# A change to a kernel

A Trainium2 kernel in Tile for eight cores. Each change is traced through the code before it is run; then its result is given, and at the end why.

## The inputs

From the reference program:

~~~python
D_MODEL = 2048
BATCH = 1
SEQ = 512
DEPTH = 1
CHUNK = 64
ATT_HEADS = 16
ATT_KV_HEADS = 4
ATT_GROUP = ATT_HEADS // ATT_KV_HEADS
ATT_HEAD_DIM = 64
ATT_Q_WIDTH = ATT_HEADS * ATT_HEAD_DIM
ATT_KV_WIDTH = ATT_KV_HEADS * ATT_HEAD_DIM
WINDOW = 128
WINDOW_CHUNKS = WINDOW // CHUNK
HG_HEADS = 8
HG_KEY_DIM = 128
HG_VAL_DIM = 128
HG_K_WIDTH = HG_HEADS * HG_KEY_DIM
HG_V_WIDTH = HG_HEADS * HG_VAL_DIM
D_FF = 5504
CONV_WIDTH = 3
N_MOD = 6
EPS = 1e-6
IN_SPLIT_SIZES = (ATT_Q_WIDTH, ATT_KV_WIDTH, ATT_KV_WIDTH, HG_K_WIDTH, HG_K_WIDTH, HG_V_WIDTH, HG_V_WIDTH, D_MODEL, D_MODEL)
IN_WIDTH = ATT_Q_WIDTH + 2 * ATT_KV_WIDTH + 2 * HG_K_WIDTH + 2 * HG_V_WIDTH + 2 * D_MODEL
kernel_name = 'hybrid_swa_sink_hgrn2_convffn_block'
_drawn_inputs = setup_float32
def setup_float32(seed: int = 0) -> dict:
    key = jax.random.key(0)
    ks = jax.random.split(key, 20)
    f32 = jnp.float32
    def dense(k, shape, fan_in):
        return jax.random.normal(k, shape, f32) * fan_in ** -0.5
    def gain(k, shape):
        return 1.0 + 0.02 * jax.random.normal(k, shape, f32)
    return {
        'x': jax.random.normal(ks[0], (BATCH, SEQ, D_MODEL), f32),
        'c': jax.random.normal(ks[1], (BATCH, D_MODEL), f32),
        'w_mod': dense(ks[2], (DEPTH, D_MODEL, N_MOD * D_MODEL), D_MODEL),
        'b_mod': 0.02 * jax.random.normal(ks[3], (DEPTH, N_MOD * D_MODEL), f32),
        'pre_mix_norm': gain(ks[4], (DEPTH, D_MODEL)),
        'w_in': dense(ks[5], (DEPTH, D_MODEL, IN_WIDTH), D_MODEL),
        'attn_sinks': jax.random.normal(ks[6], (DEPTH, ATT_HEADS), f32),
        'hg_lower_bounds': 0.1 * jax.random.normal(ks[7], (DEPTH + 1, HG_K_WIDTH), f32),
        'hg_out_norm': gain(ks[8], (DEPTH, HG_V_WIDTH)),
        'w_branch_a': dense(ks[9], (DEPTH, ATT_Q_WIDTH, D_MODEL), ATT_Q_WIDTH),
        'w_branch_b': dense(ks[10], (DEPTH, HG_V_WIDTH, D_MODEL), HG_V_WIDTH),
        'w_out': dense(ks[11], (DEPTH, D_MODEL, D_MODEL), D_MODEL),
        'post_mix_norm': gain(ks[12], (DEPTH, D_MODEL)),
        'pre_ffn_norm': gain(ks[13], (DEPTH, D_MODEL)),
        'w_ffn_up': dense(ks[14], (DEPTH, D_MODEL, 2 * D_FF), D_MODEL),
        'ffn_conv_w': dense(ks[15], (DEPTH, CONV_WIDTH, D_FF), CONV_WIDTH),
        'ffn_conv_b': 0.02 * jax.random.normal(ks[16], (DEPTH, D_FF), f32),
        'w_ffn_down': dense(ks[17], (DEPTH, D_FF, D_MODEL), D_FF),
        'post_ffn_norm': gain(ks[18], (DEPTH, D_MODEL)),
    }
def setup_float32(seed=0):
    import zlib
    import numpy as np
    out = dict(_drawn_inputs(seed))
    spreads = {}
    factors = {'pre_mix_norm': 4.715,
     'hg_lower_bounds': 8.0,
     'hg_out_norm': 6.868,
     'post_mix_norm': 5.176,
     'pre_ffn_norm': 13.019,
     'ffn_conv_b': 44.198,
     'post_ffn_norm': 71.17}
    for name, (base, spread) in spreads.items():
        noise = np.random.default_rng([zlib.crc32(name.encode()), seed]).standard_normal(out[name].shape)
        drawn = base * np.exp(spread * noise) if base else spread * noise
        out[name] = jnp.asarray(drawn.astype(out[name].dtype))
    for name, factor in factors.items():
        out[name] = (out[name] * factor).astype(out[name].dtype)
    return out
def setup_inputs():
    return {k: jnp.asarray(v).astype(jnp.bfloat16) for k, v in setup_float32(0).items()}
~~~

## The kernel

This version passes the check below.

~~~python
import contextlib
import numpy as np
import concourse.bass as bass
from concourse import mybir
BF = mybir.dt.bfloat16
F32 = mybir.dt.float32
U16 = mybir.dt.uint16
I32 = mybir.dt.int32
A = mybir.AluOpType
AF = mybir.ActivationFunctionType
AX = mybir.AxisListType
G8 = [list(range(8))]
C8 = ("core_a", "core_b", "hbm")
EPS = 1e-6
D = 2048
T = 512
def input_shard_spec():
    return {
        "x": (None, None, C8),
        "pre_mix_norm": (None, C8),
        "post_mix_norm": (None, C8),
        "pre_ffn_norm": (None, C8),
        "post_ffn_norm": (None, C8),
        "attn_sinks": (None, C8),
        "hg_lower_bounds": (None, C8),
        "hg_out_norm": (None, C8),
        "w_branch_a": (None, None, C8),
        "w_branch_b": (None, None, C8),
        "w_out": (None, None, C8),
        "ffn_conv_w": (None, None, C8),
        "ffn_conv_b": (None, C8),
        "w_ffn_down": (None, None, C8),
    }
LEVELS = (64, 32, 16, 8, 4, 2, 1)
def constant_table():
    p = np.arange(128)[:, None]
    f = np.arange(128)[None, :]
    ident = (p == f)
    dist = np.abs(64 + (p % 64) - f)
    scan = np.tile(f != 0, (128, 4))
    masks = [ident] + [((p // (2 * h)) == (f // (2 * h))) & (p % (2 * h) < h) & (f % (2 * h) >= h) for h in LEVELS]
    return np.concatenate([m.astype(np.float32) for m in [ident, dist, scan, *masks]], axis=1)
def slope_table():
    head = 2 * np.arange(8)[None, :] + np.arange(128)[:, None] // 64
    return np.exp2(-8.0 * (head + 1) / 16).astype(np.float32)
def kernel(tc, ins, outs):
    nc = tc.nc
    import ml_dtypes
    V, S, P, PE, SY = nc.vector, nc.scalar, nc.gpsimd, nc.tensor, nc.sync
    out = outs[0][0]
    table = nc.inline_tensor(constant_table().astype(ml_dtypes.bfloat16), name="ctab")
    slopes = nc.inline_tensor(slope_table(), name="slopetab")
    pid = SY.partition_id()
    gpid = P.partition_id()
    with tc.sbuf_pool(name="sb", bufs=1) as sb, tc.psum_pool(name="ps", bufs=1) as ps, contextlib.ExitStack() as stack:
        pools = [sb]
        def t(shape, dt, name, tag=None, bufs=None, pool=None):
            kw = {}
            if tag:
                kw["tag"] = tag
            if bufs:
                kw["bufs"] = bufs
            return (pool or pools[-1]).tile(shape, dt, name=name, **kw)
        def phase(name):
            if len(pools) > 1:
                pools.pop()
                stack.close()
            pools.append(stack.enter_context(tc.sbuf_pool(name=name, bufs=1, reuse_waits="tile")))
        def acc(name, shape=(128, 512), dt=F32):
            return ps.tile(list(shape), dt, name=name, tag="acc", bufs=3)
        def mm(name, shape=(128, 512), dt=F32):
            return ps.tile(list(shape), dt, name=name, tag="mm", bufs=3)
        def tr(name, shape, dt=BF):
            return ps.tile(list(shape), dt, name=name, tag="tr", bufs=2)
        loads = []
        def follow(later, earlier, sync):
            kind = mybir.DependencyClass.Sync if sync else mybir.DependencyClass.NoSync
            tc.add_manual_dep(later.ins, earlier.ins.name, mybir.DependencyInfo(kind, mybir.DependencyReason.DATA), reason="order by hand")
        def load(dst, src, after=None, parts=1):
            n = dst.shape[1] // parts
            for i in range(parts):
                d = SY.dma_start(out=dst[:, i * n : i * n + n], in_=src[:, i * n : i * n + n])
                for one in loads[-2:-1] + [after] * (after is not None):
                    follow(d, one, True)
                loads.append(d)
        def table_set(name, after):
            p = S.preload_act_table_set(name)
            if after is not None:
                follow(p, after, False)
            return p
        first_set = table_set("natural_log_exp_and_others", None)
        xs = t([128, 4, 256], BF, "xs")
        SY.dma_start(out=xs[:], in_=ins["x"][0].rearrange("(a p) d -> p a d", p=128))
        ct = t([128, 128 + 128 + 512 + 8 * 128], BF, "ct")
        c16 = t([16, 128], BF, "c16")
        S.dma_start(out=c16[:], in_=ins["c"][0].rearrange("(k p) -> k p", p=128))
        S.dma_start(out=ct[:, 0:128], in_=table[:, 0:128])
        rows = t([10, 256], BF, "rows")
        P.dma_start(out=rows[0:6, :], in_=ins["b_mod"][0].rearrange("(m n) -> m n", m=6)[:, bass.ds(gpid * 256, 256)])
        for i, n in enumerate(["pre_mix_norm", "post_mix_norm", "pre_ffn_norm", "post_ffn_norm"]):
            P.dma_start(out=rows[6 + i : 7 + i, :], in_=ins[n][0:1, :])
        ident = ct[:, 0:128]
        dist = ct[:, 128:256]
        scanm = ct[:, 256:768]
        masks = [ct[:, 768 + 128 * i : 896 + 128 * i] for i in range(8)]
        epst = t([128, 1], F32, "epst")
        V.memset(epst[:], EPS)
        def rsqrt(dst, src, scale):
            S.activation(out=dst, in_=src, func=AF.Ln, scale=scale, bias=epst[:])
            return S.activation(out=dst, in_=dst, func=AF.Exp, scale=-0.5)
        wmod = ins["w_mod"][0].rearrange("(h k p) (m n) -> p h k m n", p=128, m=6, h=2)
        wms = {}
        def load_mod(m, after=None):
            for h in range(2):
                w = t([128, 8, 256], BF, "wm%d_%d" % (m, h), tag="wm", bufs=4, pool=sb)
                load(w[:], wmod[:, h, :, m, bass.ds(pid * 256, 256)], after)
                wms[m, h] = w
        load_mod(1)
        load_mod(0)
        win = ins["w_in"][0].rearrange("(k p) n -> p k n", p=128)
        wis = {}
        def load_in(name, cols, after=None):
            w = t([128, 16, sum(n for n, _ in cols)], BF, "w_" + name, tag="w_" + name, pool=sb)
            o = 0
            for n, col in cols:
                load(w[:, :, o : o + n], win[:, :, bass.ds(col, n)], after, 2 if n > 64 else 1)
                o += n
            wis[name] = w
        load_in("ga", [(256, pid * 256 + 5632)])
        hT = [t([128, 8, T], BF, "hT%d" % j, tag="D%d" % j) for j in range(2)]
        oaG = t([128, 8, T], BF, "oaG", tag="E0")
        obG = t([128, 2, 8, 256], BF, "obG", tag="E1")
        mgG = [t([128, 2, 8, 256], BF, "mgG%d" % i) for i in range(2)]
        sxg = t([128, 8, 4], F32, "sxg")
        sg = [t([128, 8, 6], F32, "sg%d" % i) for i in range(2)]
        sc_all = t([128, 2, 4, 128], F32, "sc", tag="x1")
        gts = [t([128, T], BF, "gt%d" % i) for i in range(4)]
        mod1 = t([128, 2, 2], F32, "mod1")
        mod2 = t([128, 4, 2], F32, "mod2")
        uv = t([128, 2, 2], F32, "uv")
        a2 = t([128, 2], F32, "a2")
        eg = t([128, T], F32, "eg", tag="ub")
        cv = t([128, 6, 4], F32, "cv")
        ssx = t([128, 4], F32, "ssx")
        rx = t([128, 4], F32, "rx")
        wba = t([128, 8, 256], BF, "wba", tag="wba")
        wbb = t([128, 8, 256], BF, "wbb", tag="wbb")
        wo = t([128, 16, 256], BF, "wo", tag="wo")
        wuA = t([128, 16, 752], BF, "wuA")
        wuB = t([128, 16, 256], BF, "wuB")
        V.memset(wuA[:, :, 304:320], 0.0)
        pa = t([128, 8, 128], BF, "pa", tag="actT")
        fg = [t([128, 8], F32, "fg%d" % a) for a in range(4)]
        one = contextlib.ExitStack()
        opened_now = [None]
        def ready_after(trigger):
            for sig in opened_now[0].barrier_signals:
                kind = mybir.DependencyInfo(mybir.DependencyClass.NoSync, mybir.DependencyReason.DATA)
                tc.add_manual_dep(sig, trigger.ins.name, kind, reason="order by hand")
        def opened(outs_, sems, stream=None):
            cc = one.enter_context(tc.collective(replica_groups=G8, shared_outs=outs_, sems=sems, stream=stream))
            free = list(cc.sems)
            opened_now[0] = cc
            def exchange(dst, src, pat, **kw):
                sem = free.pop(0)
                inc = cc.remote_dma_broadcast_einops(dst, src, remote_sem=sem, repeat=pat, **kw)
                cc.wait_inc(sem, inc, acquire=[dst])
                return cc.last_trigger
            return exchange
        exchange = opened([sxg[:]], 36)
        ssp = t([128, 4], F32, "ssp")
        jx = t([128, 256], BF, "jx", tag="xj")
        for a in range(4):
            V.scalar_tensor_tensor(out=jx[:], in0=xs[:, a, :], scalar=1.0, in1=xs[:, a, :], op0=A.mult, op1=A.mult, accum_out=ssp[:, a : a + 1])
        exchange(sxg[:], ssp[:], "R p f -> S p R f")
        one.close()
        exchange = opened([hT[0][:], hT[1][:], oaG[:], obG[:], mgG[0][:]], 7)
        ce = t([16, 128], F32, "ce")
        S.activation(out=ce[:], in_=c16[:], func=AF.Exp, scale=-1.0)
        V.tensor_scalar(out=ce[:], in0=ce[:], scalar1=1.0, scalar2=None, op0=A.add)
        V.reciprocal(out=ce[:], in_=ce[:])
        cs = t([16, 128], BF, "cs")
        V.tensor_tensor(out=cs[:], in0=ce[:], in1=c16[:], op=A.mult)
        pc = tr("pc", [128, 16])
        PE.transpose(pc[:], cs[:], ident[0:16, 0:16])
        cT = t([128, 16], BF, "cT")
        V.tensor_copy(out=cT[:], in_=pc[:])
        pv = tr("pv", [128, 2, 10])
        for j in range(2):
            PE.transpose(pv[:, j, :], rows[:, 128 * j : 128 * j + 128], ident[0:10, 0:10])
        vec = t([128, 2, 10], F32, "vec")
        V.tensor_copy(out=vec[:], in_=pv[:])
        def modulation(m, dst, after=None, after_v=None):
            pm = tr("pm", (128, 2, 2), F32)
            for h in range(2):
                for j in range(2):
                    for k in range(8):
                        one_ = PE.matmul(pm[:, h, j : j + 1], wms[m, h][:, k, 128 * j : 128 * j + 128], cT[:, 8 * h + k : 8 * h + k + 1], start=k == 0, stop=k == 7)
                        if after is not None:
                            follow(one_, after, False)
            add = V.tensor_tensor(out=dst, in0=pm[:, 0, :], in1=vec[:, :, m], op=A.add)
            if after_v is not None:
                follow(add, after_v, False)
            V.tensor_tensor(out=dst, in0=dst, in1=pm[:, 1, :], op=A.add)
        V.tensor_reduce(out=ssx[:], in_=sxg[:].rearrange("p r f -> p f r"), axis=AX.X, op=A.add)
        rsqrt(rx[:], ssx[:], 1.0 / D)
        px = [mm("px%d" % j) for j in range(2)]
        for a in range(4):
            dg = t([128, 128], BF, "dg", bufs=2)
            V.tensor_scalar(out=dg[:], in0=ident, scalar1=rx[:, a : a + 1], scalar2=None, op0=A.mult)
            for j in range(2):
                PE.matmul(px[j][:, a * 128 : a * 128 + 128], xs[:, a, 128 * j : 128 * j + 128], dg[:], start=True, stop=True)
        modulation(1, mod1[:, 1, :])
        modulation(0, mod1[:, 0, :])
        V.scalar_tensor_tensor(out=mod1[:, 1, :], in0=mod1[:, 1, :], scalar=1.0, in1=vec[:, :, 6], op0=A.add, op1=A.mult)
        hown = [t([128, T], BF, "hown%d" % j, tag="ho%d" % j) for j in range(2)]
        S.activation(out=hown[0][:], in_=px[0][:], func=AF.Identity, scale=mod1[:, 1, 0:1], bias=mod1[:, 0, 0:1])
        hready = V.tensor_scalar(out=hown[1][:], in0=px[1][:], scalar1=mod1[:, 1, 1:2], scalar2=mod1[:, 0, 1:2], op0=A.mult, op1=A.add)
        for j in range(2):
            exchange(hT[j][:], hown[j][:], "R p f -> S p R f")
        load_in("f", [(128, pid * 128 + 1536)], hready)
        load_in("q", [(128, pid * 128 + 2560)])
        load_in("kv", [(64, (pid >> 1) * 64 + 1024), (64, (pid >> 1) * 64 + 1280)])
        load_in("a", [(128, pid * 128)])
        load_in("i", [(128, pid * 128 + 3584)])
        load_in("g", [(128, pid * 128 + 4608)])
        load_in("gb", [(256, pid * 256 + 7680)])
        load_mod(2)
        load(wba[:], ins["w_branch_a"][0].rearrange("(k p) n -> p k n", p=128))
        load(wbb[:], ins["w_branch_b"][0].rearrange("(k p) n -> p k n", p=128))
        load_mod(4)
        load(wo[:], ins["w_out"][0].rearrange("(k p) n -> p k n", p=128), parts=2)
        wup = ins["w_ffn_up"][0].rearrange("(k p) (c n) -> p k c n", p=128, c=2)
        load(wuA[:, :, 0:304], wup[:, :, 0, bass.ds(pid * 688, 304)], None, 2)
        proj_start = []
        def project(name, o, lo=0, n=T):
            a = acc("z" + name)
            for j in range(2):
                for r in range(8):
                    ins_ = PE.matmul(a[:, 0:n], wis[name][:, 2 * r + j, o : o + 128], hT[j][:, r, lo : lo + n], start=j + r == 0, stop=j + r == 8)
                    proj_start.append(ins_)
            return a[:, 0:n]
        def exp_neg(dst, z, after=None):
            S.activation(out=dst, in_=z, func=AF.Exp, scale=-1.0)
            clamp = V.tensor_scalar(out=dst, in0=dst, scalar1=2.0**60, scalar2=None, op0=A.min)
            if after is not None:
                follow(clamp, after, False)
        def gate(i, lo, n, after=None):
            z = project("ga" if i < 2 else "gb", 128 * (i % 2), lo, n)
            ge = t([128, T], F32, "ge", tag="ge", pool=sb)
            exp_neg(ge[:, 0:n], z, after)
            S.activation(out=ge[:, 0:n], in_=ge[:, 0:n], func=AF.Ln, bias=1.0)
            return S.activation(out=gts[i][:, lo : lo + n], in_=ge[:, 0:n], func=AF.Exp, scale=-1.0)
        gate(0, 0, T)
        def later(**kw):
            follow(P.dma_start(**kw), proj_start[0], True)
        hgr = t([3, 128], BF, "hgr")
        sinkb = t([128, 1], BF, "sinkb")
        cvr = t([4, 688], BF, "cvr")
        later(out=hgr[0:2, :], in_=ins["hg_lower_bounds"][:, :])
        later(out=hgr[2:3, :], in_=ins["hg_out_norm"][:, :])
        for h in range(2):
            later(out=sinkb[64 * h : 64 * h + 64, :], in_=ins["attn_sinks"][0:1, h : h + 1].to_broadcast([64, 1]))
        slope = t([128, 1], F32, "slope")
        later(out=slope[:], in_=slopes[:, bass.ds(gpid, 1)])
        later(out=ct[:, 128:1792], in_=table[:, 128:1792])
        later(out=cvr[0:3, :], in_=ins["ffn_conv_w"][0])
        later(out=cvr[3:4, :], in_=ins["ffn_conv_b"][:, :])
        gate(1, 0, T)
        phase("proj")
        pt = t([128, 4, 128], BF, "pt")
        V.memset(pt[:], 0.0)
        ones = t([128, 128], BF, "ones")
        V.memset(ones[:], 1.0 / 128)
        zf = project("f", 0)
        plb = tr("plb", [128, 3])
        PE.transpose(plb[:], hgr[:], ident[0:3, 0:3])
        lbv = t([128, 3], F32, "lbv", pool=sb)
        V.tensor_copy(out=lbv[:], in_=plb[:])
        ld = t([128, 1], F32, "ld")
        V.tensor_tensor(out=ld[:], in0=lbv[:, 1:2], in1=lbv[:, 0:1], op=A.subtract)
        lb2 = t([128, 2], F32, "lb2")
        S.activation(out=lb2[:, 0:1], in_=ld[:], func=AF.Exp)
        S.activation(out=lb2[:, 1:2], in_=ld[:], func=AF.Exp, scale=-1.0)
        V.tensor_scalar(out=lb2[:], in0=lb2[:], scalar1=1.0, scalar2=None, op0=A.add)
        V.reciprocal(out=lb2[:], in_=lb2[:])
        e1 = t([128, T], F32, "e1", tag="f0")
        l1 = t([128, T], F32, "l1", tag="f1")
        exp_neg(e1[:], zf)
        S.activation(out=l1[:], in_=e1[:], func=AF.Ln, bias=1.0)
        lf = t([128, T], F32, "lf", tag="df", bufs=2)
        S.activation(out=lf[:], in_=e1[:], func=AF.Ln, scale=lb2[:, 0:1], bias=1.0)
        V.tensor_tensor(out=lf[:], in0=lf[:], in1=l1[:], op=A.subtract)
        bc = t([128, T], F32, "bc")
        V.tensor_tensor_scan(out=bc[:], data0=scanm, data1=lf[:], initial=0.0, op0=A.mult, op1=A.add)
        S.activation(out=l1[:], in_=l1[:], func=AF.Exp, scale=-1.0)
        kT = t([128, T], BF, "kT")
        V.tensor_tensor(out=kT[:], in0=e1[:], in1=l1[:], op=A.mult)
        zq = project("q", 0)
        eq = t([128, T], F32, "eq", tag="f0")
        exp_neg(eq[:], zq)
        S.activation(out=eq[:], in_=eq[:], func=AF.Ln, bias=1.0)
        S.activation(out=eq[:], in_=eq[:], func=AF.Exp, scale=-1.0)
        qT = t([128, T], BF, "qT")
        V.scalar_tensor_tensor(out=qT[:], in0=eq[:], scalar=lb2[:, 1:2], in1=zq, op0=A.mult, op1=A.mult)
        def level(i, kk, qq):
            s = mm("lev", (128, 4, 128))
            for a in range(4):
                PE.matmul(s[:, a, :], kk[:, a * 128 : a * 128 + 128], qq[:, a * 128 : a * 128 + 128], start=True, stop=True)
            m = masks[i].bitcast(U16)
            if i == 0:
                V.copy_predicated(out=pt[:], mask=m.unsqueeze(1).to_broadcast([128, 4, 128]), data=s[:])
            else:
                h = LEVELS[i - 1]
                half = lambda v: v.rearrange("p a (n h) -> p a n h", h=2 * h)[:, :, :, h : 2 * h]
                mh = m.rearrange("p (n h) -> p n h", h=2 * h)[:, :, h : 2 * h]
                n = 64 // h
                V.copy_predicated(out=half(pt[:]), mask=mh.unsqueeze(1).to_broadcast([128, 4, n, h]), data=half(s[:]))
        def decay_level(i):
            h = LEVELS[i]
            n = T // (2 * h)
            bv = bc[:].rearrange("p (n h) -> p n h", h=2 * h)
            df = t([128, n, 2 * h], F32, "df", tag="df", bufs=2)
            (P if i >= 2 else V).tensor_tensor(out=df[:], in0=bv, in1=bv[:, :, h - 1 : h].to_broadcast([128, n, 2 * h]), op=A.subtract)
            ee = t([128, n, 2 * h], BF, "ee", tag="ee", bufs=2)
            S.activation(out=ee[:, :, h : 2 * h], in_=df[:, :, h : 2 * h], func=AF.Exp)
            S.activation(out=ee[:, :, 0:h], in_=df[:, :, 0:h], func=AF.Exp, scale=-1.0)
            kq = t([128, n, 2 * h], BF, "kq", tag="kq", bufs=2)
            qv = qT[:].rearrange("p (n h) -> p n h", h=2 * h)
            kv_ = kT[:].rearrange("p (n h) -> p n h", h=2 * h)
            V.tensor_tensor(out=kq[:, :, h : 2 * h], in0=qv[:, :, h : 2 * h], in1=ee[:, :, h : 2 * h], op=A.mult)
            V.tensor_tensor(out=kq[:, :, 0:h], in0=kv_[:, :, 0:h], in1=ee[:, :, 0:h], op=A.mult)
            kf = kq[:].rearrange("p n h -> p (n h)")
            level(i + 1, kf, kf)
        zkv = project("kv", 0)
        level(0, kT, qT)
        k2 = t([128, T], BF, "k2", tag="ho0", pool=sb)
        S.activation(out=k2[0:64, :], in_=zkv[0:64, :], func=AF.Copy)
        S.activation(out=k2[64:128, :], in_=zkv[0:64, :], func=AF.Copy)
        vT = t([128, T], BF, "vT", tag="vT")
        S.activation(out=vT[64:128, :], in_=zkv[64:128, :], func=AF.Copy)
        decay_level(0)
        zqa = project("a", 0)
        qa = t([128, T], BF, "qa", tag="qa")
        S.activation(out=qa[:], in_=zqa, func=AF.Copy)
        decay_level(1)
        decay_level(2)
        bias = t([128, 128], F32, "bias", tag="xj", pool=sb)
        V.tensor_scalar(out=bias[:], in0=dist, scalar1=slope[:], scalar2=-1.0, op0=A.mult, op1=A.mult)
        sink = t([128, 1], F32, "sink")
        V.tensor_copy(out=sink[:], in_=sinkb[:])
        pvt = tr("pvt", [128, 8, 64])
        for c in range(8):
            lo = max(0, 64 * c - 64)
            w = 64 * c + 64 - lo
            PE.transpose(pvt[0:w, c, :], vT[64:128, lo : lo + w], ident[64:128, 64:128])
        va = t([128, 8, 64], BF, "va", tag="ho1", pool=sb)
        S.activation(out=va[0:64, 0, :], in_=pvt[0:64, 0, :], func=AF.Copy)
        S.activation(out=va[:, 1:8, :], in_=pvt[:, 1:8, :], func=AF.Copy)
        mx = t([128, 8], F32, "mx")
        scs = []
        for hf in range(2):
            s = mm("sat", (128, 4, 128))
            for i in range(4):
                c = hf * 4 + i
                lo = max(0, 64 * c - 64)
                w = 64 * c + 64 - lo
                for h in range(2):
                    PE.matmul(s[64 * h : 64 * h + 64, i, 0:w], qa[64 * h : 64 * h + 64, 64 * c : 64 * c + 64], k2[64 * h : 64 * h + 64, lo : lo + w], start=True, stop=True)
            sc = sc_all[:, hf]
            if hf == 0:
                V.memset(sc[:, 0, 64:128], -1e30)
                V.scalar_tensor_tensor(out=sc[:, 0, 0:64], in0=s[:, 0, 0:64], scalar=0.125, in1=bias[:, 64:128], op0=A.mult, op1=A.add)
                V.scalar_tensor_tensor(out=sc[:, 1:4, :], in0=s[:, 1:4, :], scalar=0.125, in1=bias[:].unsqueeze(1).to_broadcast([128, 3, 128]), op0=A.mult, op1=A.add)
            else:
                V.scalar_tensor_tensor(out=sc, in0=s[:], scalar=0.125, in1=bias[:].unsqueeze(1).to_broadcast([128, 4, 128]), op0=A.mult, op1=A.add)
            V.tensor_reduce(out=mx[:, 4 * hf : 4 * hf + 4], in_=sc, axis=AX.X, op=A.max)
            scs.append(sc)
        decay_level(3)
        nm = t([128, 8], F32, "nm")
        V.tensor_scalar(out=nm[:], in0=mx[:], scalar1=sink[:], scalar2=-1.0, op0=A.max, op1=A.mult)
        den = t([128, 8], F32, "den")
        for c in range(8):
            S.activation(out=pa[:, c, :], in_=scs[c // 4][:, c % 4, :], func=AF.Exp, bias=nm[:, c : c + 1], accum_out=den[:, c : c + 1])
        es = t([128, 8], F32, "es")
        S.activation(out=es[:], in_=nm[:], func=AF.Exp, bias=sink[:])
        zv = acc("zv", (128, 4, 128))
        for a in range(4):
            for j in range(2):
                for r in range(8):
                    PE.matmul(zv[:, a, :], hT[j][:, r, a * 128 : a * 128 + 128], wis["i"][:, 2 * r + j, :], start=j + r == 0, stop=j + r == 8)
        modulation(2, mod2[:, 0, :])
        V.tensor_tensor(out=uv[:, 0, :], in0=mod2[:, 0, :], in1=vec[:, :, 7], op=A.mult)
        vt = t([128, 4, 128], BF, "vt")
        S.activation(out=vt[:], in_=zv[:], func=AF.Copy)
        decay_level(4)
        V.tensor_tensor(out=den[:], in0=den[:], in1=es[:], op=A.add)
        V.reciprocal(out=den[:], in_=den[:])
        V.tensor_tensor(out=pa[:, 0:5, :], in0=pa[:, 0:5, :], in1=den[:, 0:5].unsqueeze(2).to_broadcast([128, 5, 128]), op=A.mult)
        P.tensor_tensor(out=pa[:, 5:8, :], in0=pa[:, 5:8, :], in1=den[:, 5:8].unsqueeze(2).to_broadcast([128, 3, 128]), op=A.mult)
        pp = tr("pp", [128, 8, 128])
        for c in range(8):
            PE.transpose(pp[:, c, :], pa[:, c, :], ident)
        paT = t([128, 8, 128], BF, "paT")
        V.tensor_copy(out=paT[:], in_=pp[:])
        poa = mm("poa")
        for c in range(8):
            w = 64 if c == 0 else 128
            for h in range(2):
                PE.matmul(poa[64 * h : 64 * h + 64, 64 * c : 64 * c + 64], va[0:w, c, :], paT[0:w, c, 64 * h : 64 * h + 64], start=True, stop=True)
        oa = t([128, T], BF, "oa", tag="vT")
        S.activation(out=oa[:], in_=poa[:], func=AF.Copy)
        exchange(oaG[:], oa[:], "R p f -> S p R f")
        zg = project("g", 0)
        modulation(4, mod2[:, 2, :])
        V.scalar_tensor_tensor(out=a2[:], in0=mod2[:, 2, :], scalar=1.0, in1=vec[:, :, 8], op0=A.add, op1=A.mult)
        decay_level(5)
        b3 = bc[:].rearrange("p (a s) -> p a s", a=4)
        dl = t([128, 4, 128], F32, "dl", tag="f1")
        V.tensor_tensor(out=dl[:], in0=b3, in1=b3[:, :, 127:128].to_broadcast([128, 4, 128]), op=A.subtract)
        ek = t([128, 4, 128], BF, "ek", tag="ee", bufs=2)
        S.activation(out=ek[:], in_=dl[:], func=AF.Exp, scale=-1.0)
        kh = t([128, 4, 128], BF, "kh", tag="kq", bufs=2)
        V.tensor_tensor(out=kh[:], in0=kT[:].rearrange("p (a s) -> p a s", a=4), in1=ek[:], op=A.mult)
        dec = t([128, 4], F32, "dec")
        S.activation(out=dec[:], in_=b3[:, :, 127], func=AF.Exp)
        pk = tr("pk", [128, 3, 128])
        for a in range(3):
            PE.transpose(pk[:, a, :], kh[:, a, :], ident)
        kh2 = t([128, 3, 128], BF, "kh2")
        V.tensor_copy(out=kh2[:], in_=pk[:])
        pg = mm("pg", (128, 3, 128))
        for a in range(3):
            PE.matmul(pg[:, a, :], kh2[:, a, :], vt[:, a, :], start=True, stop=True)
        eb = t([128, T], BF, "eb", tag="ee", bufs=2)
        S.activation(out=eb[:], in_=bc[:], func=AF.Exp)
        qh = t([128, T], BF, "qh")
        V.tensor_tensor(out=qh[:], in0=qT[:], in1=eb[:], op=A.mult)
        st = t([128, 3, 128], F32, "st", tag="f0")
        stb = t([128, 3, 128], BF, "stb")
        V.tensor_copy(out=st[:, 0, :], in_=pg[:, 0, :])
        for a in (1, 2):
            V.scalar_tensor_tensor(out=st[:, a, :], in0=st[:, a - 1, :], scalar=dec[:, a : a + 1], in1=pg[:, a, :], op0=A.mult, op1=A.add)
        V.tensor_copy(out=stb[:], in_=st[:])
        decay_level(6)
        exp_neg(eg[:], zg)
        S.activation(out=eg[:], in_=eg[:], func=AF.Ln, bias=1.0)
        zgs = t([128, T], BF, "zgs", tag="ho0", pool=sb)
        V.tensor_scalar(out=zgs[:], in0=zg, scalar1=lbv[:, 2:3], scalar2=None, op0=A.mult)
        po = mm("po", (128, 4, 128))
        for a in range(4):
            PE.matmul(po[:, a, :], vt[:, a, :], pt[:, a, :], start=True, stop=a == 0)
            if a:
                PE.matmul(po[:, a, :], stb[:, a - 1, :], qh[:, a * 128 : a * 128 + 128], start=False, stop=True)
        osq = t([128, T], BF, "osq", tag="kq", bufs=2)
        pof = po[:].rearrange("p a s -> p (a s)")
        S.activation(out=osq[:], in_=pof, func=AF.Square)
        pn = mm("pn")
        PE.matmul(pn[:], ones[:], osq[:], start=True, stop=True)
        rn = t([128, T], F32, "rn", tag="f1")
        S.activation(out=rn[:], in_=pn[:], func=AF.Ln, bias=epst[:])
        V.scalar_tensor_tensor(out=rn[:], in0=rn[:], scalar=0.5, in1=eg[:], op0=A.mult, op1=A.add)
        S.activation(out=rn[:], in_=rn[:], func=AF.Exp, scale=-1.0)
        og = t([128, T], F32, "og", tag="f0")
        V.tensor_tensor(out=og[:], in0=zgs[:], in1=pof, op=A.mult)
        ob = t([128, T], BF, "ob", tag="qa")
        for hf in range(2):
            cols = slice(hf * 256, hf * 256 + 256)
            V.tensor_tensor(out=ob[:, cols], in0=og[:, cols], in1=rn[:, cols], op=A.mult)
            exchange(obG[:, hf], ob[:, cols], "R p f -> S p R f")
        gate(2, 0, 256)
        gate(3, 0, 256)
        mga = t([128, 2, T], BF, "mga", tag="wm", bufs=4, pool=sb)
        for j in range(2):
            ya = acc("ya")
            for k in range(8):
                PE.matmul(ya[:], wba[:, k, 128 * j : 128 * j + 128], oaG[:, k, :], start=k == 0, stop=k == 7)
            V.tensor_tensor(out=mga[:, j, :], in0=ya[:], in1=gts[j][:], op=A.mult)
        phase("late")
        x1 = t([128, 4, 256], F32, "x1", tag="x1", pool=sb)
        ub = t([128, 2, 256], F32, "ub", tag="ub", pool=sb)
        wuC = t([128, 16, 384], BF, "wuC")
        identf = t([128, 128], F32, "identf", pool=sb)
        V.tensor_copy(out=identf[:], in_=ident)
        last_yb = [None]
        last_mg = [None]
        last_send = [None]
        def branch(hf, after):
            cols = slice(hf * 256, hf * 256 + 256)
            mg = t([128, 2, 256], BF, "mg", bufs=2)
            for j in range(2):
                yb = acc("yb", (128, 256))
                for k in range(8):
                    last_yb[0] = PE.matmul(yb[:], wbb[:, k, 128 * j : 128 * j + 128], obG[:, hf, k, :], start=k == 0, stop=k == 7)
                    follow(last_yb[0], after, False)
                m1 = t([128, 258], F32, "m1", tag="apad", bufs=2)
                V.tensor_tensor(out=m1[:, 0:256], in0=yb[:], in1=gts[2 + j][:, cols], op=A.mult)
                last_mg[0] = V.tensor_tensor(out=mg[:, j, :], in0=m1[:, 0:256], in1=mga[:, j, cols], op=A.add)
                last_send[0] = exchange(mgG[hf][:, j], mg[:, j, :], "R p f -> S p R f")
        def broadcast_row(i, after=None, after_v=None):
            pu = mm("pu", (128, 256))
            for j in range(2):
                ubc = t([128, 128], F32, "ubc", bufs=2)
                V.tensor_copy(out=ubc[:], in_=uv[:, i, j : j + 1].to_broadcast([128, 128]))
                one_ = PE.matmul(pu[:, 128 * j : 128 * j + 128], ubc[:], identf[:], start=True, stop=True)
                if after is not None:
                    follow(one_, after, False)
            cp = V.tensor_copy(out=ub[:, i, :], in_=pu[:])
            if after_v is not None:
                follow(cp, after_v, False)
            return one_
        zus = {}
        last_ln = [None]
        last_z = [None]
        last_stat = [None]
        last_xn = [None, None]
        last_h2 = [None]
        def out_proj(hf, after=None):
            stat = t([128, 6], F32, "stat", bufs=2)
            zu = t([128, 2, 256], F32, "zu", tag="zu", bufs=2)
            zs = [mm("z", (128, 256)) for a in range(2)]
            for j in range(2):
                for a in range(2):
                    for q in range(8):
                        last_z[0] = PE.matmul(zs[a][:], mgG[hf][:, j, q, a * 128 : a * 128 + 128], wo[:, 2 * q + j, :], start=j + q == 0, stop=j + q == 8)
                        if after is not None:
                            follow(last_z[0], after, False)
            for a in range(2):
                z = zs[a]
                jk = t([128, 256], BF, "jk", tag="xj", pool=sb)
                S.activation(out=jk[:], in_=z[:], func=AF.Square, accum_out=stat[:, 3 * a : 3 * a + 1])
                V.tensor_tensor(out=zu[:, a, :], in0=z[:], in1=ub[:, 0, :], op=A.mult)
                jk2 = t([128, 256], BF, "jk2", tag="jk2")
                V.scalar_tensor_tensor(out=jk2[:], in0=zu[:, a, :], scalar=2.0, in1=xs[:, 2 * hf + a, :], op0=A.mult, op1=A.mult, accum_out=stat[:, 3 * a + 1 : 3 * a + 2])
                jk3 = t([128, 256], BF, "jk3", tag="xj", pool=sb)
                last_stat[0] = S.activation(out=jk3[:], in_=zu[:, a, :], func=AF.Square, accum_out=stat[:, 3 * a + 2 : 3 * a + 3])
            zus[hf] = zu
            return stat
        def second_norm(hf, after=None):
            zu = zus[hf]
            ss = t([128, 2, 3], F32, "ss", bufs=2)
            V.tensor_reduce(out=ss[:].rearrange("p a b -> p (a b)"), in_=sg[hf][:].rearrange("p r f -> p f r"), axis=AX.X, op=A.add)
            rz = t([128, 2], F32, "rz", bufs=2)
            rsqrt(rz[:], ss[:, :, 0], 1.0 / D)
            t1 = t([128, 2], F32, "t1", bufs=2)
            for a in range(2):
                V.scalar_tensor_tensor(out=t1[:, a : a + 1], in0=ss[:, a, 2:3], scalar=rz[:, a : a + 1], in1=ss[:, a, 1:2], op0=A.mult, op1=A.add)
            for a in range(2):
                V.scalar_tensor_tensor(out=t1[:, a : a + 1], in0=t1[:, a : a + 1], scalar=rz[:, a : a + 1], in1=ssx[:, 2 * hf + a : 2 * hf + a + 1], op0=A.mult, op1=A.add)
            clamp = V.tensor_scalar(out=t1[:], in0=t1[:], scalar1=0.0, scalar2=None, op0=A.max)
            rsqrt(t1[:], t1[:], 1.0 / D)
            h2 = t([128, 2, 256], BF, "h2", tag="ho0", pool=sb)
            xn = t([128, 2, 256], BF, "xn", tag="ho1", pool=sb)
            ph = tr("ph", [128, 2, 256])
            for a in range(2):
                follow(V.scalar_tensor_tensor(out=x1[:, 2 * hf + a, :], in0=zu[:, a, :], scalar=rz[:, a : a + 1], in1=xs[:, 2 * hf + a, :], op0=A.mult, op1=A.add), clamp, False)
                if a == 0:
                    last_xn[1] = S.activation(out=xn[:, a, :], in_=x1[:, 2 * hf + a, :], func=AF.Copy, scale=t1[:, a : a + 1])
                else:
                    last_xn[0] = V.tensor_scalar(out=xn[:, a, :], in0=x1[:, 2 * hf + a, :], scalar1=t1[:, a : a + 1], scalar2=None, op0=A.mult)
                for j in range(2):
                    one_ = PE.transpose(ph[:, j, a * 128 : a * 128 + 128], xn[:, a, j * 128 : j * 128 + 128], ident)
                    if after is not None:
                        follow(one_, after, False)
            last_h2[0] = V.tensor_scalar(out=h2[:, 0, :], in0=ph[:, 0, :], scalar1=a2[:, 0:1], scalar2=mod2[:, 1, 0:1], op0=A.mult, op1=A.add)
            last_ln[0] = S.activation(out=h2[:, 1, :], in_=ph[:, 1, :], func=AF.Identity, scale=a2[:, 1:2], bias=mod2[:, 1, 1:2])
            for j in range(2):
                last_send[0] = exchange(h2G[hf][:, j], h2[:, j, :], "R p f -> S p R f")
            return one_
        branch(0, broadcast_row(0))
        load_mod(3, last_mg[0])
        load(wuB[:], wup[:, :, 1, bass.ds(pid * 688, 256)], None, 2)
        gate(2, 256, 256, last_mg[0])
        gate(3, 256, 256, last_mg[0])
        h2G = [t([128, 2, 8, 256], BF, "h2G%d" % i, tag="D%d" % i, pool=sb) for i in range(2)]
        act = [t([128, 2, 8, 256], BF, "act%d" % m, tag="w_g%s" % "ab"[m], pool=sb) for m in range(2)]
        actG = {(m, hf): act[m][:, hf] for m in range(2) for hf in range(2)}
        for m, names in ((2, "fq"), (3, ("kv", "a")), (4, "ig")):
            for hf in range(2):
                actG[m, hf] = t([128, 8, 256], BF, "act%d%d" % (m, hf), tag="w_" + names[hf], pool=sb)[:]
        fA = [t([128, 2, 8, 256], BF, "fA%d" % i, tag="E%d" % i, pool=sb) for i in range(2)]
        actT = t([128, 3, T], BF, "actT", tag="actT", pool=sb)
        one.close()
        exchange = opened(
            [mgG[1][:], h2G[0][:], h2G[1][:], sg[0][:], sg[1][:], actT[:], *(a[:] for a in act), *(actG[m, hf] for m in (2, 3, 4) for hf in range(2))], 20, "late"
        )
        ready_after(last_send[0])
        stat = out_proj(0)
        sg0_send = exchange(sg[0][:], stat[:], "R p f -> S p R f")
        branch(1, last_z[0])
        modulation(3, mod2[:, 1, :], last_yb[0])
        turned = second_norm(0)
        load(wuA[:, :, 320:752], wup[:, :, 1, bass.ds(pid * 688 + 256, 432)], last_ln[0], 4)
        stat = out_proj(1, turned)
        exchange(sg[1][:], stat[:], "R p f -> S p R f")
        load(wuC[:], wup[:, :, 0, bass.ds(pid * 688 + 304, 384)], last_stat[0], 4)
        load_mod(5)
        pcv = tr("pcv", [128, 6, 4])
        FIRST = (0, 128, 304, 432, 560, 256)
        for m in range(6):
            lo = FIRST[m]
            w = 128 if m < 5 else 48
            PE.transpose(pcv[0:w, m, :], cvr[:, lo : lo + w], ident[0:4, 0:4])
        V.tensor_copy(out=cv[:, 0:5, :], in_=pcv[:, 0:5, :])
        V.tensor_copy(out=cv[0:48, 5, :], in_=pcv[0:48, 5, :])
        atail = t([128, 6, 2], F32, "atail", pool=sb)
        last_gelu = [None]
        last_up = [None]
        gelu_set = [None]
        wdn = ins["w_ffn_down"][0].rearrange("(s f) n -> s f n", s=8)
        wds = []
        def load_down():
            for m in range(5):
                w = t([128, 8, 256], BF, "wd%d" % m, tag=("wba", "wbb", "wm", "wm", "wm")[m], bufs=4 if m > 1 else 1, pool=sb)
                load(w[:], wdn[:, FIRST[m] : FIRST[m] + 128, :].rearrange("s p n -> p s n"))
                wds.append(w)
            wdt = t([128, 3, 256], BF, "wdt", pool=sb)
            for s in range(8):
                SY.dma_start(out=wdt[16 * s : 16 * s + 16, :, :], in_=wdn[s, 256:304, :].rearrange("(q p) n -> p q n", p=16))
            return wdt
        last_av = [None]
        def up_mat(hf, m, after=None):
            after = after or last_up[0]
            pu2 = (acc if m in (0, 5, 3) else mm)("pu2", (128, 2, 256))
            if m < 2:
                cols = (wuA, 128 * m, 128), (wuB, 128 * m, 128)
            elif m < 5:
                cols = (wuC, 128 * m - 256, 128), (wuA, 128 * m + 112, 128)
            else:
                cols = ((wuA, 256, 112),)
            for c, (wt, lo, n) in enumerate(cols):
                for j in range(2):
                    for q in range(8):
                        last_up[0] = PE.matmul(pu2[0:n, c, :], wt[:, 2 * q + j, lo : lo + n], h2G[hf][:, j, q, :], start=j + q == 0, stop=j + q == 8)
                        if after is not None:
                            follow(last_up[0], after, False)
            pa_, pb_ = (pu2[:, 0, :], pu2[:, 1, :]) if m < 5 else (pu2[0:48, 0, :], pu2[64:112, 0, :])
            return pa_, pb_
        def up_finish(hf, m, pa_, pb_, after=()):
            w = 128 if m < 5 else 48
            apad = t([128, 258], F32, "apad", tag="apad", bufs=2)
            if hf == 0:
                head_op = V.memset(apad[:, 0:2], 0.0)
            else:
                head_op = V.tensor_copy(out=apad[0:w, 0:2], in_=atail[0:w, m, :])
            held_back = last_av[0] if hf or m > 1 else None
            if held_back is not None:
                follow(head_op, held_back, False)
            if after:
                follow(head_op, after[0], False)
            cp = S.activation(out=apad[0:w, 2:258], in_=pa_, func=AF.Copy)
            if after:
                follow(cp, after[1], False)
            if hf == 0:
                V.tensor_copy(out=atail[0:w, m, :], in_=apad[0:w, 256:258])
            cvd = t([128, 256], F32, "cvd", tag="cvd", bufs=2)
            cv_op = V.tensor_scalar(out=cvd[0:w, :], in0=pa_, scalar1=cv[0:w, m, 2:3], scalar2=cv[0:w, m, 3:4], op0=A.mult, op1=A.add)
            if after:
                follow(cv_op, after[0], False)
            if held_back is not None:
                follow(cv_op, held_back, False)
            for i in (1, 0):
                V.scalar_tensor_tensor(out=cvd[0:w, :], in0=apad[0:w, i : i + 256], scalar=cv[0:w, m, i : i + 1], in1=cvd[0:w, :], op0=A.mult, op1=A.add)
            gl = t([128, 256], F32, "gl", tag="gl", bufs=2)
            last_gelu[0] = S.activation(out=gl[0:w, :], in_=cvd[0:w, :], func=AF.Gelu_apprx_tanh)
            follow(last_gelu[0], gelu_set[0], False)
            av = t([128, 256], BF, "av", tag="gt%d" % ((0, 1, 3, 0, 1, 2)[m] if hf == 0 else (3, 0, 2, 3, 0, 1)[m]), pool=sb)
            if m == 5:
                bs = t([48, 256], F32, "bs", tag="zu", bufs=2)
                S.activation(out=bs[:], in_=pb_, func=AF.Copy)
                pb_ = bs[:]
            last_av[0] = V.tensor_tensor(out=av[0:w, :], in0=gl[0:w, :], in1=pb_, op=A.mult)
            if m < 5:
                last_send[0] = exchange(actG[m, hf], av[:], "R p f -> S p R f")
            else:
                last_send[0] = exchange(actT[:, :, hf * 256 : hf * 256 + 256], av[0:48, :], "R (q p) f -> S (R p) q f", sizes={"p": 16})
        first = up_mat(0, 0)
        second = up_mat(0, 1)
        turned = second_norm(1, last_up[0])
        gelu_set[0] = table_set("gelu_apprx_tanh_and_others", last_ln[0])
        up_finish(0, 0, *first, after=tuple(last_xn))
        up_finish(0, 1, *second, after=(last_h2[0], last_ln[0]))
        for m in (5, 2, 3, 4):
            up_finish(0, m, *up_mat(0, m, turned if m == 5 else None))
        wdt = load_down()
        row = None
        for m in (0, 1, 5, 2, 3, 4):
            up_finish(1, m, *up_mat(1, m, row))
            row = None
            if m == 1:
                modulation(5, mod2[:, 3, :], last_up[0], last_av[0])
                V.tensor_tensor(out=uv[:, 1, :], in0=mod2[:, 3, :], in1=vec[:, :, 9], op=A.mult)
            if m == 2:
                row = broadcast_row(1, last_up[0], last_av[0])
        one.close()
        exchange = opened([*(f[:] for f in fA), *(f[:] for f in fg)], 9, "last")
        ready_after(last_send[0])
        last_set = table_set("natural_log_exp_and_others", last_gelu[0])
        sqs, yus, exps, fos = [], [], [], []
        def finish(a, y):
            fr = t([128, 1], F32, "fr", bufs=2)
            rd = V.tensor_reduce(out=fr[:], in_=fg[a][:], axis=AX.X, op=A.add)
            ln = S.activation(out=fr[:], in_=fr[:], func=AF.Ln, scale=1.0 / D, bias=epst[:])
            follow(ln, last_set, False)
            exps.append(S.activation(out=fr[:], in_=fr[:], func=AF.Exp, scale=-0.5))
            follow(exps[-1], last_set, False)
            fo = t([128, 256], BF, "fo", tag="gt%d" % a, pool=sb)
            fos.append(V.scalar_tensor_tensor(out=fo[:], in0=y[:], scalar=fr[:], in1=x1[:, a, :], op0=A.mult, op1=A.add))
            fG = fA[a // 2][:, a % 2]
            n = 64 if a == 3 else 128
            for lo in range(0, 128, n):
                exchange(fG[lo : lo + n], fo[lo : lo + n, :], "R p f -> S p R f")
                SY.dma_start(out=out[a * 128 + lo : a * 128 + lo + n, :], in_=fG[lo : lo + n].rearrange("p r f -> p (r f)"))
        for a in range(4):
            hf = a // 2
            tk = slice(a % 2 * 128, a % 2 * 128 + 128)
            y = (mm if a < 2 else acc)("y", (128, 256))
            n = 0
            before = last_up[0]
            for m in (0, 1, 5, 2, 3, 4):
                pieces = [(actT[:, q, a * 128 : a * 128 + 128], wdt[:, q, :]) for q in range(3)] if m == 5 else [(actG[m, hf][:, s, tk], wds[m][:, s, :]) for s in range(8)]
                for left, right in pieces:
                    last_up[0] = PE.matmul(y[:], left, right, start=n == 0, stop=n == 42)
                    follow(last_up[0], before, False)
                    n += 1
            fs = t([128, 1], F32, "fs", bufs=2)
            jk = t([128, 256], F32, "jkf", tag="gl", bufs=2)
            sqs.append(S.activation(out=jk[:], in_=y[:], func=AF.Square, accum_out=fs[:]))
            yu = t([128, 256], F32, "yu", tag="cvd", bufs=2)
            yus.append(V.tensor_tensor(out=yu[:], in0=y[:], in1=ub[:, 1, :], op=A.mult))
            if a:
                follow(sqs[a], exps[a - 1], False)
                follow(yus[a], fos[a - 1], False)
            exchange(fg[a][:], fs[:], "R p f -> S p (R f)")
            finish(a, yu)
        one.close()
~~~

## The check

Each version is built for the chip and then run in the instruction-level simulator with its race detector on. The run must end, and the outputs must be finite and agree with the reference within bounds. A version can fail by a data race, a semaphore race, a deadlock, NaN or inf, wrong values, a read of memory that it has not written, or a refusal by the build. The simulator fills memory that was never written with NaN and refuses most reads of bytes that still belong to an earlier tile. Tile gives a tile its slot at its first write; tiles of one tag take their slots in the order in which the code first writes them, while other ready work may be reordered; a deadlock over slots is found when the kernel is built.

## Change 1, to the kernel above

~~~diff
--- before.py
+++ after.py
@@ -526,9 +526,10 @@
                         if after is not None:
                             follow(last_z[0], after, False)
             for a in range(2):
+                jk = t([128, 256], BF, "jk", tag="jk%d" % a)
+                S.activation(out=jk[:], in_=zs[a][:], func=AF.Square, accum_out=stat[:, 3 * a : 3 * a + 1])
+            for a in range(2):
                 z = zs[a]
-                jk = t([128, 256], BF, "jk", tag="xj", pool=sb)
-                S.activation(out=jk[:], in_=z[:], func=AF.Square, accum_out=stat[:, 3 * a : 3 * a + 1])
                 V.tensor_tensor(out=zu[:, a, :], in0=z[:], in1=ub[:, 0, :], op=A.mult)
                 jk2 = t([128, 256], BF, "jk2", tag="jk2")
                 V.scalar_tensor_tensor(out=jk2[:], in0=zu[:, a, :], scalar=2.0, in1=xs[:, 2 * hf + a, :], op0=A.mult, op1=A.mult, accum_out=stat[:, 3 * a + 1 : 3 * a + 2])
@@ -697,6 +698,8 @@
         ready_after(last_send[0])
         last_set = table_set("natural_log_exp_and_others", last_gelu[0])
         sqs, yus, exps, fos = [], [], [], []
+        def store(a, lo, n):
+            return SY.dma_start(out=out[a * 128 + lo : a * 128 + lo + n, :], in_=fA[a // 2][lo : lo + n, a % 2].rearrange("p r f -> p (r f)"))
         def finish(a, y):
             fr = t([128, 1], F32, "fr", bufs=2)
             rd = V.tensor_reduce(out=fr[:], in_=fg[a][:], axis=AX.X, op=A.add)
@@ -710,7 +713,8 @@
             n = 64 if a == 3 else 128
             for lo in range(0, 128, n):
                 exchange(fG[lo : lo + n], fo[lo : lo + n, :], "R p f -> S p R f")
-                SY.dma_start(out=out[a * 128 + lo : a * 128 + lo + n, :], in_=fG[lo : lo + n].rearrange("p r f -> p (r f)"))
+                if a != 2:
+                    store(a, lo, n)
         for a in range(4):
             hf = a // 2
             tk = slice(a % 2 * 128, a % 2 * 128 + 128)
@@ -723,6 +727,8 @@
                     last_up[0] = PE.matmul(y[:], left, right, start=n == 0, stop=n == 42)
                     follow(last_up[0], before, False)
                     n += 1
+            if a == 3:
+                follow(store(2, 0, 128), last_up[0], True)
             fs = t([128, 1], F32, "fs", bufs=2)
             jk = t([128, 256], F32, "jkf", tag="gl", bufs=2)
             sqs.append(S.activation(out=jk[:], in_=y[:], func=AF.Square, accum_out=fs[:]))
~~~

### Trace

1. The diff, hunk by hunk.
 - `out_proj`: both Squares of `zs[a]` move ahead of the `zu` loop. `jk` goes from tag `xj` in `sb` to tags `jk0`/`jk1` in the open pool `late`, 512 bytes each.
 - A helper `store(a, lo, n)` on SY reads `fA[a // 2][lo : lo + n, a % 2]`.
 - `finish` skips the store for `a == 2`.
 - In trip `a == 3`, `store(2, 0, 128)` comes after the matmuls, with a Sync edge from `last_up[0]`.

2. Are both z tiles complete when the Squares read them? `zs = [mm(...) for a in range(2)]` takes two of the three `mm` banks. The matmul loop ends each sum at `stop=j + q == 8`, that is j=1, q=7, and the Squares come after the whole loop. `accum_out` goes to `stat` columns 0 and 3; V writes 1 and 4, and the later Squares 2 and 5. All six are written before `exchange(sg[hf][:], stat[:], ...)`.

3. ACT now runs Square z0, Square z1, jk3(0), jk3(1). V runs z0*ub, jk2(0), z1*ub, jk2(1). Can V and ACT touch one bank together? The Trainium skill's PSUM page says even two reads of one bank and quadrant collide. Tile orders two engines on one tensor's bank, so V on z0 follows Square z0, and V on z1 follows Square z1. No ACT instruction waits on a V instruction that waits for a later ACT one: jk3(0) needs `zu[:, 0, :]`, which needs only Square z0.

4. Slots: `jk0` and `jk1` have one buffer each. In `out_proj(1)`, `jk0` takes the slot of `out_proj(0)`, whose only accessor is an earlier ACT Square. Tag `xj` now sees `jx`, `bias`, then four `jk3`; `bias` was last read by the score operations, long before. The bytes of `late` that held `proj` tiles carry tile waits through `reuse_waits="tile"`, and every `proj` reader precedes this code. No slot cycle.

5. Space. `sb`, in bytes per partition with 32-byte padding:
 - `xs` 2048, `ct` 3584, `c16` 256, `rows` 512, `wm` 16384, `w_ga` and `w_gb` 16384, six other `w_` tags 24576.
 - D tags 16384, E tags 16384, `mgG` 16384, `x1` 4096, gates 4096, `ub` 2048, `wba`/`wbb` 8192, `wo` 8192, `wuA` 24064, `wuB` 8192, `actT` 3072.
 - `ho` 2048, `ge` 2048, `cvr` 1376, `wdt` 1536, `xj`, `ce`, `dg`, `identf` 512 each, `cs` and `hgr` 256 each, `sxg` and `sg` 512, remaining small tiles 768.
 This comes to about 185,700. `proj` sums to about 25,600. `late` is `wuC` 12288, `zu` 4096, `apad` 2112, `cvd` and `gl` 4096, `mg` and `ubc` 2048, `jk2` 512, small 384, now plus 1024: 26,560. The peak is about 212,260 against about 208 KiB. It fits by some 700 bytes; a hidden reserve of that size is not printed.

6. Is the address in `store` the old one? Formerly `fG = fA[a // 2][:, a % 2]`, then `fG[lo : lo + n]`; now both indices are in one subscript. For a=0: `fA[0][0:128, 0]`. For a=2: `fA[1][0:128, 0]`, rows 256 to 383. For a=3, lo=64: `fA[1][64:128, 1]`, rows 448 to 511. Each is `[n, 8, 256]`, rearranged to n by 2048. Each of the 512 rows is stored once.

7. Does `store(2)` still follow arrival of the data? The exchange in `finish(2)` calls `cc.wait_inc(sem, inc, acquire=[dst])` on `fA[1][:, 0]`; the store is traced later and reads those bytes, so it depends on that acquire. Writes for a=3 land in `fA[1][:, 1]`, other bytes. Exchanges remain four `fg` plus 1+1+1+2 `fo`, nine for nine semaphores.

8. Can the new Sync edge close a cycle? `last_up[0]` is then the final matmul of a=3. It reads `actG[m, 1]`, `actT`, `wds` and `wdt`, all filled by earlier loads and exchanges, and writes an `acc` bank of three; y(2) holds another. No matmul waits for a store. The send of `fo(2)` on each peer needs only `fg[2]`, exchanged before trip 3. SY work queued behind the store, `store(3)` included, is delayed only. An SP DMA with a Sync edge from a compute instruction is what `load(..., after=...)` already builds.

9. Weighing: no ordering fault or wrong index appears. The riskiest new access is the late read of `fA[1][:, 0]`, closed by the acquire on that range. The remaining doubt is space, with about 700 bytes left. The forecast is a pass.

Verdict before the run: it passes the check (chance of passing: 83 in 100).

### Result

The version was refused by the build.

~~~text
ValueError: Not enough space for pool "late" with 26.9375 kb per partition, max_allocated=0 in MemoryType.SB. There was 26.5 kb per partition left
Pool allocated at kernel.py:85
~~~

## Trying a fix

The message says pool `late` wants 26.9375 kb, 27,584 bytes per partition, where 26.5 kb, 27,136, are left: 448 too many. Recounted: `wuC` 12288, `zu` 4096, `apad` 2112, `cvd` and `gl` 4096, `mg` 2048, `ubc` 1024, `jk2` 512, six small tags 384, sum 26,560; the new `jk0` and `jk1` add 1,024 and give exactly 27,584. Step 5 counted `mg` and `ubc` together as 2048 instead of 3072. The line with `tag="jk%d" % a` set the refusal off, since 26,560 fits. The repair must free at least 448 bytes without moving the Squares back. Nothing reads `jk`, and ACT alone writes it and `jk3`, so it can use the 512-byte tag `xj` of `sb` again. One shared tag in `late` would leave only 64 bytes.

~~~diff
--- before.py
+++ after.py
@@ -527,5 +527,5 @@
                             follow(last_z[0], after, False)
             for a in range(2):
-                jk = t([128, 256], BF, "jk", tag="jk%d" % a)
+                jk = t([128, 256], BF, "jk", tag="xj", pool=sb)
                 S.activation(out=jk[:], in_=zs[a][:], func=AF.Square, accum_out=stat[:, 3 * a : 3 * a + 1])
             for a in range(2):
~~~

`late` falls to 26,560 bytes, 25.9375 kb against 26.5 kb left, and `sb` does not grow because `xj` is still 512 bytes. The tag's first writes stay in code order on ACT: Square z0, Square z1, then the two `jk3`, so no slot cycle arises. The risk is what the refusal hid: the delayed `store(2, 0, 128)` with its Sync edge from a matmul. Its acquire still covers the bytes and no matmul waits for it, so a pass is likely. Chance of passing: 90 in 100.

The patched version passed the check.

The run confirms that `late` fits once `jk` is back on `xj`, and that the hoisted Squares and the delayed `store(2, 0, 128)` pass together. The patched version was not run on a chip. The patch cures the fault for the check. It gives up only the separate slots `jk0` and `jk1`; both Squares stay ahead of the `zu` loop. No hunk was tested alone.

## Why change 1 failed

The deciding rule comes from the message: a pool must fit in what is left per partition. Before the change `jk` used tag `xj` of `sb`, a slot that `jx`, `bias` and `jk3` need anyway, so it cost `late` nothing. That left 576 bytes free, less than the two new tags take.

On a chip. The build refuses this version, so no program exists and nothing reaches a chip.

The trace in hindsight. Step 5 went wrong. It reached the right place but wrote "`mg` and `ubc` 2048". `mg` is `[128, 2, 256]` BF with `bufs=2`, 2048 alone, so the 1024 of `ubc` were left out. The step's "26,560" is therefore the size of `late` before the change, not after it.

With the step's own 185,700 for `sb`, the peak is about 213,284, above 212,992. The step's own figures, with the pair added rightly, show the refusal by some 290 bytes even with no hidden reserve.

Having found a margin of about 700 bytes, step 5 closed on a possible reserve instead of adding each tag separately. Step 9 repeats the false margin in "with about 700 bytes left" and rests its forecast on it. The pass of the patched version agrees with steps 2, 3 and 6 to 8, whose accesses it keeps.

To carry over. When a scratch tile moves from a shared tag to new tags in a nearly full pool, add every tag of that pool on its own as the padded bytes of its largest tile times `bufs`, and check that the growth equals the new tags exactly.
